# A change to a kernel

A Trainium2 kernel in Tile. Each change is traced through the code before it is run; then its result is given, and at the end why.

## The inputs

From the reference program:

~~~python
D_MODEL = 1024
BATCH = 1
SEQ = 512
DEPTH = 1
D_MIX = D_MODEL
D_CONV = D_MIX // 2
D_ATTN = D_MIX - D_CONV
CONV_WIDTH = 3
CONV_GROUPS = 8
HEAD_DIM = 64
V_DIM = 2 * HEAD_DIM
N_HEADS = D_ATTN // V_DIM
Q_WIDTH = N_HEADS * 2 * HEAD_DIM
D_IN = 3 * D_CONV + 2 * Q_WIDTH + N_HEADS * V_DIM
Q_BLOCK = 128
N_EXPERT_GROUPS = 4
EXPERTS_PER_GROUP = 8
TOP_K = 2
D_EXPERT = D_MODEL // 2
EPS = 1e-6
kernel_name = "hymba_conv_diffattn_hmoe_layer"
_drawn_inputs = setup_inputs
def setup_inputs(seed: int = 0) -> dict:
    key = jax.random.key(seed)
    ks = jax.random.split(key, 20)
    f32 = jnp.float32
    G, E, F = N_EXPERT_GROUPS, EXPERTS_PER_GROUP, D_EXPERT
    def nrm(k, shape, scale):
        return jax.random.normal(k, shape, f32) * scale
    return {
        "x": nrm(ks[0], (BATCH, SEQ, D_MODEL), 1.0),
        "attn_norm_g": 1.0 + nrm(ks[1], (DEPTH, D_MODEL), 0.02),
        "w_in": nrm(ks[2], (DEPTH, D_MODEL, D_IN), D_MODEL ** -0.5),
        "conv_w": nrm(ks[3], (DEPTH, CONV_WIDTH, D_CONV), CONV_WIDTH ** -0.5),
        "conv_out_g": 1.0 + nrm(ks[4], (DEPTH, D_CONV), 0.02),
        "q_norm_g": 1.0 + nrm(ks[5], (DEPTH, HEAD_DIM), 0.02),
        "k_norm_g": 1.0 + nrm(ks[6], (DEPTH, HEAD_DIM), 0.02),
        "lambda_q1": nrm(ks[7], (DEPTH, HEAD_DIM), 0.1),
        "lambda_k1": nrm(ks[8], (DEPTH, HEAD_DIM), 0.1),
        "lambda_q2": nrm(ks[9], (DEPTH, HEAD_DIM), 0.1),
        "lambda_k2": nrm(ks[10], (DEPTH, HEAD_DIM), 0.1),
        "attn_subln_g": 1.0 + nrm(ks[11], (DEPTH, V_DIM), 0.02),
        "w_out": nrm(ks[12], (DEPTH, D_MIX, D_MODEL), D_MIX ** -0.5),
        "ffn_norm_g": 1.0 + nrm(ks[13], (DEPTH, D_MODEL), 0.02),
        "w_router_group": nrm(ks[14], (DEPTH, D_MODEL, G), D_MODEL ** -0.5),
        "w_router_expert": nrm(ks[15], (DEPTH, D_MODEL, G * E), D_MODEL ** -0.5),
        "w_exp_gate": nrm(ks[16], (DEPTH, G, E, D_MODEL, F), D_MODEL ** -0.5),
        "w_exp_up": nrm(ks[17], (DEPTH, G, E, D_MODEL, F), D_MODEL ** -0.5),
        "w_exp_down": nrm(ks[18], (DEPTH, G, E, F, D_MODEL), F ** -0.5),
    }
def setup_inputs(seed=0):
    import zlib
    import numpy as np
    out = dict(_drawn_inputs(seed))
    spreads = {}
    factors = {'conv_out_g': 9.578,
     'q_norm_g': 2.965,
     'k_norm_g': 3.057,
     'lambda_q2': 4.067,
     'lambda_k2': 6.71,
     'attn_subln_g': 11.789,
     'lambda_q1': 8.0,
     'lambda_k1': 8.0,
     'ffn_norm_g': 5.679}
    for name, (base, spread) in spreads.items():
        noise = np.random.default_rng([zlib.crc32(name.encode()), seed]).standard_normal(out[name].shape)
        drawn = base * np.exp(spread * noise) if base else spread * noise
        out[name] = __import__('jax').numpy.asarray(drawn.astype(out[name].dtype))
    for name, factor in factors.items():
        out[name] = (out[name] * factor).astype(out[name].dtype)
    return out
~~~

## The kernel

This version passes the check below. Parts that the changes do not touch are left out, as marked.

~~~python
import math
from contextlib import ExitStack
import concourse.bass as bass
import concourse.tile as tile
from concourse import mybir
from concourse._compat import with_exitstack
F32 = mybir.dt.float32
F32R = mybir.dt.float32r
F16 = mybir.dt.float16
BF = mybir.dt.bfloat16
I32 = mybir.dt.int32
AF = mybir.ActivationFunctionType
OP = mybir.AluOpType
AX = mybir.AxisListType
P = 128
D = 1024
S = 512
NT = S // P
KD = D // P
NG = 4
NEG = 8
NE = NG * NEG
FE = 512
SLOTS = 64
NH = 4
HD = 64
EPS = 1e-6
# ... lines 28 to 34 stand in the diff
          ffn_norm_g, w_router_group, w_router_expert, w_exp_gate, w_exp_up, w_exp_down, out):
    nc = tc.nc
    V, A, T = nc.vector, nc.scalar, nc.tensor
    cons = ctx.enter_context(tc.tile_pool(name="cons", bufs=1))
    ring = ctx.enter_context(tc.tile_pool(name="ring", bufs=RING))
    ps_cm = tc.tile_pool(name="ps1", bufs=1, space=bass.MemoryType.PSUM)
    psum = ps_cm.__enter__()
    BANKS = {"A": 2, "K": 2, "S": 2, "T": 1, "O": 1}
    ctx.enter_context(tc.manual_schedule())
    def bank(tag, name, shape=(P, 512)):
        return psum.tile(list(shape), F32, name=name, tag=tag, bufs=BANKS[tag])
    def rtile(name, shape, dt=F32):
        return ring.tile(list(shape), dt, name=name, tag="w")
    def bc(ap, n):
        return ap.to_broadcast(n)
    c1_cm = tc.tile_pool(name="c1", bufs=1, reuse_waits="tile")
    c1 = c1_cm.__enter__()
    ws_cm = tc.tile_pool(name="ws", bufs=2, side="right", reuse_waits="tile")
    ws = ws_cm.__enter__()
    pt_cm = tc.tile_pool(name="pt", bufs=1, reuse_waits="tile")
    pt = pt_cm.__enter__()
    pq_cm = tc.tile_pool(name="pq", bufs=1, reuse_waits="tile")
# ... lines 57 to 72 left out
    def load_w(n):
        while n_loaded[0] <= min(n, len(tiles) - 1):
# ... lines 75 to 77 left out
            raws[i] = ws.tile([P, nk, ncol], F32, name="raw", tag="raw", bufs=3)
            nc.sync.dma_start(raws[i], w[0].rearrange("(k p) f -> p k f", p=P)[:, k0:k0 + nk, c0:c0 + ncol])
    def split_w(i):
        if i < N_END:
            _, k0, nk, c0, ncol = tiles[i]
            his[i] = ws.tile([P, nk, ncol], F32R, name="whi", tag="whi")
            los[i] = ws.tile([P, nk, ncol], F32R, name="wlo", tag="wlo")
            A.activation(his[i], raws[i], AF.Copy)
            if i < 4:
                split_lo(i)
            else:
                add(chain(True), 0 if i < 12 else 2, split_lo, i, key=("lo", i))
    def split_lo(i):
        V.tensor_sub(los[i], raws.pop(i), his[i].bitcast(F32))
        load_w(i + 3)
    def split(hi, lo, raw):
        A.activation(hi, raw, AF.Copy)
        V.tensor_sub(lo, raw, hi.bitcast(F32))
    def mm3(o, lh, ll, rh, rl, start, stop):
        T.matmul(o, lh, rh, start=start, stop=False)
        T.matmul(o, lh, rl, start=False, stop=False)
        T.matmul(o, ll, rh, start=False, stop=stop)
    A.preload_act_table_set("natural_log_exp_and_others")
    y = cons.tile([P, NT, D], F32, name="y")
    xr = x[0].rearrange("(c p) d -> p c d", p=P)
    ga = pq.tile([8, P], F32, name="ga")
    nc.sync.dma_start(ga, attn_norm_g.rearrange("o (k p) -> (o k) p", p=P))
    for i in range(4):
        nc.sync.dma_start(y[:, :, 256 * i:256 * i + 256], xr[:, :, 256 * i:256 * i + 256])
        if i < 3:
            load_w(i)
    jp = pq.tile([P, P], I32, name="jp")
    nc.gpsimd.iota(jp, pattern=[[1, P]], base=0, channel_multiplier=-1)
    gst = pq.tile([27, P], F32, name="gst")
    G = nc.gpsimd
    G.dma_start(gst[0:4], conv_out_g.rearrange("o (k p) -> (o k) p", p=P))
    G.dma_start(gst[4:16], conv_w.rearrange("o w (k p) -> (o w k) p", p=P))
    G.dma_start(gst[16:17], attn_subln_g)
    for r, g in ((17, q_norm_g), (18, k_norm_g)):
# ... lines 117 to 124 stand in the diff
    wr = ring.tile([P, KD, NG + NE], F32, name="wr", tag="w")
    qk_raw = {b: rtile(f"qk{b}", [P, NT, 512]) for b in range(2)}
    G.dma_start(wr[:, :, 0:NG], w_router_group[0].rearrange("(k p) g -> p k g", p=P))
    G.dma_start(wr[:, :, NG:], w_router_expert[0].rearrange("(k p) g -> p k g", p=P))
# ... lines 129 to 134 stand in the diff
    G.iota(prio32, pattern=[[-1, NE]], base=NE, channel_multiplier=0, allow_small_or_imprecise_dtypes=True)
    eidx = cons.tile([P, NE], F32, name="eidx")
    G.iota(eidx, pattern=[[1, NE]], base=0, channel_multiplier=0,
           allow_small_or_imprecise_dtypes=True)
    idf = cons.tile([P, P], F32, name="idf")
    V.tensor_scalar(idf, jp, 0.0, None, op0=OP.is_equal)
    eps = cons.tile([P, 1], F32, name="eps")
    V.memset(eps, EPS)
    def rsqrt(dst, src, scale, pool, n, via=None):
        v = pool.tile([P, n], F32, name="rv", bufs=2)
        z = pool.tile([P, n], F32, name="rz", bufs=2)
        V.tensor_scalar(v, src, scale, EPS, op0=OP.mult, op1=OP.add)
        A.activation(z, v, AF.Ln)
        A.activation(z, z, AF.Exp, scale=-0.5)
        V.scalar_tensor_tensor(v, v, -0.5, z, op0=OP.mult, op1=OP.mult)
        V.tensor_mul(v, v, z)
        V.scalar_tensor_tensor(dst, v, 1.5, z, op0=OP.add, op1=OP.mult)
    tick = [0]
    chains = []
    def chain(first=False):
        c = {"items": [], "last": tick[0]}
        chains.insert(0 if first else len(chains), c)
# ... lines 157 to 159 left out
    def emit(c):
        c["items"].pop(0)[1]()
        c["last"] = tick[0]
    def drain(n):
        for c in list(chains):
            while n and c["items"] and tick[0] - c["last"] >= c["items"][0][0]:
# ... lines 166 to 169 left out
    def upto(key):
        for c in chains:
            while any(k == key for _, _, k in c["items"]):
# ... lines 173 to 181 left out
    def fill(n):
        for _ in range(n):
            if step(gen) == 0:
                return
    gT = cons.tile([P, 35], F32, name="gT")
    pg = bank("A", "pg")
    T.transpose(pg[:, 0:8], ga, idf[0:8, 0:8])
    V.tensor_copy(gT[:, 0:8], pg[:, 0:8])
    ssq = cons.tile([P, NT, 2], F32, name="ssq")
    rstd = cons.tile([P, NT], F32, name="rstd")
    xh = [rtile(f"xh{i}", [P, 4, S], F32R) for i in range(2)]
    xl = [rtile(f"xl{i}", [P, 4, S], F32R) for i in range(2)]
    def x_transposed(k):
        p = bank("SSTO"[k % 4], "pxt", (P, NT, P))
        for c in range(NT):
            T.transpose(p[:, c], y[:, c, k * P:(k + 1) * P], idf)
        p = p.rearrange("p a b -> p (a b)")
        h, l = xh[k // 4][:, k % 4], xl[k // 4][:, k % 4]
        A.activation(h, p, AF.Copy, scale=gT[:, k:k + 1])
        V.scalar_tensor_tensor(l, p, gT[:, k:k + 1], h.bitcast(F32), op0=OP.mult, op1=OP.subtract)
# ... lines 202 to 207 left out
    blk = pt.tile([P, P], F32, name="blk")
    tri = cons.tile([P, P], BF, name="tri")
    onesb = cons.tile([P, P], BF, name="onesb")
    wrg = c1.tile([P, KD, NG + NE], F32, name="wrg")
    g_sub = cons.tile([P, 1], F32, name="g_sub")
    g_q = cons.tile([P, 1], F32, name="g_q")
    nlam = cons.tile([P, 1], F32, name="nlam")
    le2 = cons.tile([P, 2], F32, name="le2")
    g_conv = gT[:, 8:12]
# ... lines 217 to 222 stand in the diff
        G.memset(onesb, 1.0)
        G.memset(onesf, 1.0)
        G.memset(blk, 0.0)
        G.memset(blk[0:HD, 0:HD], 1.0)
        G.memset(blk[HD:P, HD:P], 1.0)
    def consts_b():
        p = bank("T", "pg2")
        T.transpose(p[:, 0:27], gst, idf[0:27, 0:27])
        V.tensor_copy(gT[:, 8:35], p[:, 0:27])
        V.tensor_scalar(g_sub, gT[:, 24:25], 1.0 - LAM0, None, op0=OP.mult)
        V.tensor_scalar(g_q, gT[:, 25:26], HD ** -0.5, None, op0=OP.mult)
    def consts_c():
        lp = lt[:, :, 0]
        V.tensor_mul(lp, lt[:, :, 0], lt[:, :, 1])
        V.tensor_reduce(le2, lp, axis=AX.X, op=OP.add)
        A.activation(le2, le2, AF.Exp)
        V.tensor_sub(nlam, le2[:, 1:2], le2[:, 0:1])
        V.tensor_scalar(nlam, nlam, LAM0, None, op0=OP.subtract)
        V.tensor_mul(wrg, wr, bc(gT[:, 27:35, None], [P, KD, NG + NE]))
    def x_squares(c):
        scr = pq.tile([P, D], F32, name="scr")
        A.activation(scr, y[:, c], AF.Square, accum_out=ssq[:, c, 0:1])
    rb = pt.tile([P, S], F32, name="rb")
    r2b = pt.tile([P, S], F32, name="r2b")
# ... lines 247 to 250 left out
    def rows_diag():
        dg.append(pq.tile([P, NT, P], F32, name="dg"))
        V.tensor_tensor(dg[0], bc(idf[:, None, :], [P, NT, P]), bc(rstd[:, :, None], [P, NT, P]), op=OP.mult)
    def rows_bcast(tag):
        p = bank(tag, "prb", (P, NT, P))
        for c in range(NT):
            T.matmul(p[:, c], onesf, dg[0][:, c], start=True, stop=True)
        p = p.rearrange("p a b -> p (a b)")
        A.activation(rb, p, AF.Copy)
        A.activation(r2b, p, AF.Square)
    def evac_qk(b, p, c):
        q = qk_raw[b][:, c]
        A.activation(q, p, AF.Copy, scale=rstd[:, c:c + 1])
    def squares_qk(b, c):
        sq = pq.tile([P, 512], F32, name="sq", bufs=2)
        A.activation(sq, qk_raw[b][:, c], AF.Square)
        V.tensor_reduce(hs[:, b, c], sq.rearrange("p (h d) -> p h d", d=HD), axis=AX.X, op=OP.add)
# ... lines 268 to 271 left out
    def dup_qk(b, m):
        d = dups[b, m] = pq.tile([P, NT, 2, HD], F32, name="dup", bufs=2)
        src = qk_raw[b][:, :, m * HD:(m + 1) * HD]
        r = hs[:, b, :, m]
        for s, eng in enumerate((G, V)):
            eng.tensor_tensor(d[:, :, s], src, bc(r[:, :, None], [P, NT, HD]), op=OP.mult)
    banks_t = {}
    def trans_qk(b, m, tag):
        p = banks_t[b, m] = bank(tag, "pst", (P, NT, P))
        d = dups.pop((b, m))
        for c in range(NT):
            T.transpose(p[:, c], d[:, c].rearrange("p a b -> p (a b)"), idf)
    def stack_qk(b, m):
        if (b, 'h') not in stack:
            stack[b, 'h'] = [rtile(f"st{b}h{i}", [P, 4, S], F32R) for i in range(2)]
            if b:
                stack[b, 'l'] = [rtile(f"st{b}l{i}", [P, 4, S], F32R) for i in range(2)]
        p = banks_t.pop((b, m)).rearrange("p a b -> p (a b)")
        h = stack[b, 'h'][m // 4][:, m % 4]
        A.activation(h, p, AF.Copy, scale=g_k if b else g_q)
        if b:
            V.scalar_tensor_tensor(stack[b, 'l'][m // 4][:, m % 4], p, g_k, h.bitcast(F32), op0=OP.mult,
                                   op1=OP.subtract)
        else:
            V.scalar_tensor_tensor(h[HD:P], p[HD:P], g_q[HD:P], h[HD:P].bitcast(F32), op0=OP.mult,
                                   op1=OP.subtract)
    def evac_v(p, c):
        if c == 0:
            vt.append(rtile("v", [P, NT, 512]))
        if c % 2:
            V.tensor_scalar(vt[0][:, c], p, rstd[:, c:c + 1], None, op0=OP.mult)
        else:
            A.activation(vt[0][:, c], p, AF.Copy, scale=rstd[:, c:c + 1])
# ... lines 305 to 367 left out
        G.tensor_tensor(l, conv[e], h.bitcast(F32), op=OP.subtract)
# ... lines 369 to 372 left out
    def stream():
        i = 0
        for b in range(3):
            banks = four(b)
            for kk in range(4):
                upto(("lo", i))
                split_w(i + 1)
                for k in range(2):
                    kg = 2 * kk + k
                    for c in range(NT):
                        ts = slice(c * P, (c + 1) * P)
# ... lines 384 to 429 left out
        def out_tile(i, jj, o, first, last):
            for j in range(2):
# ... lines 432 to 434 left out
                for c in range(NT):
                    ts = slice(c * P, (c + 1) * P)
# ... lines 437 to 475 left out
    def softmax_a(h, i):
# ... lines 477 to 479 left out
        l = pc.tile([P, 2], F32, name="l", bufs=2)
        pp = pc.tile([P, 2, S], F32, name="pp", bufs=2)
        for m in range(2):
            V.tensor_reduce(nm[:, m:m + 1], s[m][:, :n], axis=AX.X, op=OP.max, negate=True)
            A.activation(pp[:, m, :n], s[m][:, :n], AF.Exp, bias=nm[:, m:m + 1], accum_out=l[:, m:m + 1])
        att[h, i] = (pp, l)
    def softmax_b(h, i):
        n = (i + 1) * P
        pp, l = att[h, i]
        if i == 0:
            ho[h, 'c2'] = pc.tile([P, NT, 2], F32, name="hc", bufs=2)
            ho[h, 'c'] = ho[h, 'c2'][:, :, 0]
        rl = ho[h, 'c2'][:, i]
        V.reciprocal(rl, l)
        V.scalar_tensor_tensor(l[:, 1:2], l[:, 0:1], rl[:, 1:2], nlam, op0=OP.mult, op1=OP.mult)
        V.scalar_tensor_tensor(pp[:, 0, :n], pp[:, 1, :n], l[:, 1:2], pp[:, 0, :n], op0=OP.mult, op1=OP.add)
    def a_transposed(h, i):
        pp, _ = att[h, i]
        p = bank("T", "pat", (P, NT, P))
        for c in range(i + 1):
            T.transpose(p[:, c], pp[:, 0, c * P:(c + 1) * P], idf)
        aT = att[h, i] = pc.tile([P, NT, P], F32, name="aT")
        A.activation(aT[:, :i + 1], p[:, :i + 1], AF.Copy)
    def av(h, i):
        aT = att.pop((h, i))
        if i == 0:
            upto(("os", h - 1))
            ho[h] = bank("O", "pav", (P, NT, P))
            ho[h, 'r'] = pc.tile([P, NT], F32, name="ro", bufs=2)
        for c in range(i + 1):
            T.matmul(ho[h][:, i], aT[:, c], vt[0][:, c, h * P:(h + 1) * P], start=(c == 0), stop=(c == i))
    def o_squares(h, i):
        so = pc.tile([P, P], F32, name="so", bufs=2)
        A.activation(so, ho[h][:, i], AF.Square, scale=ho[h, 'c'][:, i:i + 1], accum_out=ho[h, 'r'][:, i:i + 1])
# ... lines 514 to 516 left out
    def o_scale(h):
        on = ho[h, 'n'] = pc.tile([P, NT, P], F32, name="on")
        V.tensor_mul(on, ho[h], bc(ho[h, 'r'][:, :, None], [P, NT, P]))
    def o_transposed(h):
        p = bank("T", "pot", (P, NT, P))
        for i in range(NT):
            T.transpose(p[:, i], ho[h, 'n'][:, i], idf)
        p = p.rearrange("p a b -> p (a b)")
        mhj, mlj = mixed(4 + h)
        A.activation(mhj, p, AF.Copy, scale=g_sub)
        V.scalar_tensor_tensor(mlj, p, g_sub, mhj.bitcast(F32), op0=OP.mult, op1=OP.subtract)
    oc = {}
    def after_av(h, i):
        if i == 0:
            oc[h] = chain()
        add(oc[h], 1, o_squares, h, i)
        if i == NT - 1:
            add(oc[h], 1, o_norm, h)
            add(oc[h], 3, o_scale, h, key=("os", h))
            add(oc[h], 2, o_transposed, h, key=("ot", h))
# ... lines 537 to 539 left out
    pc_cm = tc.tile_pool(name="pc", bufs=1, reuse_waits="tile")
# ... lines 541 to 553 left out
        prev = u
    a_transposed(*prev)
    fill(3)
    av(*prev)
    after_av(*prev)
    fill(18)
    flush()
    pc_cm.__exit__(None, None, None)
# ... lines 562 to 567 stand in the diff
        load_w(N_END + j)
        split(w1h[:, 2 * j:2 * j + 2], w1l[:, 2 * j:2 * j + 2], raws.pop(N_END + j))
    def h_add(c, half, p):
        ys = y[:, c, half * 512:(half + 1) * 512]
        V.tensor_add(ys, ys, p)
        sq = po.tile([P, 512], F32, name="hsq")
        A.activation(sq, ys, AF.Square, accum_out=ssq[:, c, half:half + 1])
    hT = {}
    prs = []
    rc = chain()
    def h_transposed(c, hf):
        if not prs:
            prs.append(bank("A", "pr", (P, NT, NG + NE)))
        p = bank("K", "pht", (P, 4, P))
        for j in range(4):
            k = 4 * hf + j
            T.transpose(p[:, j], y[:, c, k * P:(k + 1) * P], idf)
        hT[c, hf] = po.tile([P, 4, P], F32, name="hT", bufs=2)
        A.activation(hT[c, hf], p, AF.Copy)
    def router(c, hf):
        for j in range(4):
            k = 4 * hf + j
            T.matmul(prs[0][:, c], hT[c, hf][:, j], wrg[:, k], start=(c == 0 and k == 0),
                     stop=(c == NT - 1 and k == KD - 1), skip_group_check=True)
# ... lines 592 to 607 stand in the diff
        mat = (w_exp_gate, w_exp_up)[j % 2] if j < 4 else w_exp_down
        src = mat[0].rearrange("g e a b -> (g e) a b")
        src = src[e] if isinstance(e, int) else src[bass.ds(e, 1)].rearrange("o a b -> (o a) b")
# ... lines 611 to 618 stand in the diff
        i = slot[0] % (RING + MORE)
        slot[0] += 1
        t = rtile("we", [P, *shape]) if i < RING else moe.tile([P, *shape], F32, name="wm", tag=f"wm{i}")
        nc.sync.dma_start(t, src)
        return t
    def pump(limit):
        while loaded[0] < len(pieces) and loaded[0] - consumed[0] < limit:
# ... lines 626 to 634 stand in the diff
        n = rstd[:, c:c + 1]
        v = rtt("hv", 2, bufs=2)
        z = rtt("hz", 1, bufs=2)
        V.tensor_add(v[:, 0:1], ssq[:, c, 0:1], ssq[:, c, 1:2])
        yield
        V.tensor_scalar(v[:, 0:1], v[:, 0:1], 1.0 / D, EPS, op0=OP.mult, op1=OP.add)
        A.activation(z, v[:, 0:1], AF.Ln)
        A.activation(z, z, AF.Exp, scale=-0.5)
        yield
        V.scalar_tensor_tensor(v[:, 1:2], v[:, 0:1], -0.5, z, op0=OP.mult, op1=OP.mult)
        yield
        V.tensor_mul(v[:, 0:1], v[:, 1:2], z)
# ... lines 647 to 665 stand in the diff
    oh2 = rtt("oh2", NT, NE)
    ohm = rtt("ohm", NT, NE, dt=BF)
    rm = rtt("rm", NT, 6)
    def top1(w, v, mx, mp, prio):
        V.tensor_reduce(mx, v, axis=AX.X, op=OP.max)
        yield
        V.scalar_tensor_tensor(w, v, mx, prio, op0=OP.is_equal, op1=OP.mult)
        yield
        V.tensor_reduce(mp, w, axis=AX.X, op=OP.max)
        yield
    def route(c):
        m = [rm[:, c, i:i + 1] for i in range(6)]
        w4 = rtt("w4", NG, bufs=2)
        pen = rtt("pen", NG, bufs=2)
        w32 = rtt("w32", NE, bufs=2)
        d32 = rtt("d32", NE, bufs=2)
        lg = prs[0][:, c, 0:NG]
        yield from top1(w4, lg, m[0], m[1], prio4)
        V.tensor_scalar(pen, w4, m[1], 1.0, op0=OP.is_equal, op1=OP.subtract)
        yield
        V.scalar_tensor_tensor(d32.rearrange("p (g e) -> p g e", g=NG), bc(pen[:, :, None], [P, NG, NEG]), 3.0e38,
                               prs[0][:, c, NG:].rearrange("p (g e) -> p g e", g=NG), op0=OP.mult, op1=OP.add)
        yield
        yield from top1(w32, d32, m[2], m[3], prio32)
        V.tensor_scalar(oh1[:, c], w32, m[3], None, op0=OP.is_equal)
        yield
        V.scalar_tensor_tensor(d32, oh1[:, c], -3.0e38, d32, op0=OP.mult, op1=OP.add)
        yield
        yield from top1(w32, d32, m[4], m[5], prio32)
        V.scalar_tensor_tensor(ohm[:, c], w32, m[5], oh1[:, c], op0=OP.is_equal, op1=OP.add)
        yield
    pps = []
    def positions(c):
        if not pps:
# ... lines 700 to 736 stand in the diff
            yield
    def advance(g, n):
        for _ in range(n):
            next(g, 0)
    tails = [tail(c) for c in range(NT)]
    def out_rest(c, js):
        ts = slice(c * P, (c + 1) * P)
        for j in js:
            mhj, mlj = mixed(j)
            mm3(ob[1][c], mhj[:, ts], mlj[:, ts], w1h[:, j - 4], w1l[:, j - 4], False, j == KD - 1)
    out_rest(0, (4,))
    for c in range(NT):
        out_rest(c, (5,))
        if c:
            router(c - 1, 1)
            advance(tails[c - 1], 9)
        out_rest(c, (6, 7))
# ... lines 754 to 779 stand in the diff
    pump(RING + MORE)
    def gates():
        eg4 = rtt("eg4", NT, NG)
        V.tensor_sub(dg4, prs[0][:, :, 0:NG], bc(rm[:, :, 0, None], [P, NT, NG]))
        V.tensor_sub(m2, rm[:, :, 4], rm[:, :, 2])
        V.tensor_sub(oh2, ohm, oh1)
        V.tensor_mul(dg4, dg4, bc(rstd[:, :, None], [P, NT, NG]))
        V.tensor_mul(m2, m2, rstd)
# ... lines 788 to 791 left out
        gate = rtt("gate", NT)
        V.tensor_reduce(gate, eg4, axis=AX.X, op=OP.add)
        V.reciprocal(gate, gate)
        w12 = rtt("w12", 2, NT)
        V.tensor_scalar(w12[:, 0], e2, 1.0, None, op0=OP.add)
        V.reciprocal(w12[:, 0], w12[:, 0])
        V.tensor_mul(w12[:, 0], w12[:, 0], gate)
        V.tensor_mul(w12[:, 1], w12[:, 0], e2)
# ... lines 800 to 865 stand in the diff
            V.scalar_tensor_tensor(nt, cnt, float(SLOTS * j), nt, op0=OP.is_gt, op1=OP.add)
        V.tensor_copy(inc[:, 0], nt)
        a = 0
        for sh in (1, 2, 4, 8, 16):
            V.tensor_copy(inc[:, 1 - a, 0:sh], inc[:, a, 0:sh])
            V.tensor_add(inc[:, 1 - a, sh:], inc[:, a, sh:], inc[:, a, :NE - sh])
            a = 1 - a
        V.tensor_copy(tot, inc[:, a, NE - 1:NE])
        V.memset(it, 0.0)
        return inc[:, a]
    def lt_(name, *shape, dt=F32):
        return lp.tile([P] + list(shape), dt, name=name)
    oc = out[0].rearrange("(c p) d -> p c d", p=P)
    def overflow(inc):
        n = nc.values_load(tot[0:1, 0:1], min_val=0, max_val=NE)
        with tc.For_i(0, n, 1):
            le = lt_("le", NE)
            ei = lt_("ei", 1)
            eb = lt_("eb", 1)
            V.tensor_scalar(le, inc, it, None, op0=OP.is_le)
            V.tensor_reduce(ei, le, axis=AX.X, op=OP.add)
            V.tensor_mul(le, le, nt)
            V.tensor_reduce(eb, le, axis=AX.X, op=OP.add)
            V.tensor_sub(eb, it, eb)
            V.tensor_scalar(eb, eb, 1.0, float(SLOTS), op0=OP.add, op1=OP.mult)
            V.tensor_scalar(it, it, 1.0, None, op0=OP.add)
            eint = lt_("eint", 1, dt=I32)
            V.tensor_copy(eint, ei)
            dyn = nc.sync.value_load(eint[0:1, 0:1], min_val=0, max_val=NE - 1)
            w = [load_piece(dyn, j) for j in range(6)]
# ... lines 896 to 1044 stand in the diff
        'w_exp_gate', 'w_exp_up', 'w_exp_down']
_OUTS = [((1, 512, 1024), 'float32')]
def kernel(**inputs):
    import numpy as _np
    import concourse.bacc as _bacc
    import concourse.tile as _tile
    from concourse import mybir as _mybir
    from concourse.bass_utils import run_bass_kernel_spmd as _run
    nc = _bacc.Bacc("TRN2", target_bir_lowering=False, num_devices=1)
    arrays, args = {}, []
    for name in _INS:
# ... lines 1056 to 1059 left out
        args.append(nc.dram_tensor(f"in_{name}_dram", a.shape, _mybir.dt.from_np(a.dtype), kind="ExternalInput").ap())
    for i, (shape, dtype) in enumerate(_OUTS):
        dt = _mybir.dt.from_np(_np.dtype(dtype))
        args.append(nc.dram_tensor(f"out_{i}_dram", shape, dt, kind="ExternalOutput").ap())
# ... lines 1064 to 1068 left out
~~~

## The check

Each version is built for the chip and then run in the instruction-level simulator with its race detector on. The run must end, and the outputs must be finite and agree with the reference within bounds. A version can fail by a data race, a semaphore race, a deadlock, NaN or inf, wrong values, a read of memory that it has not written, or a refusal by the build. The simulator fills memory that was never written with NaN and refuses most reads of bytes that still belong to an earlier tile. Tile gives a tile its slot at its first write; tiles of one tag take their slots in the order in which the code first writes them, while other ready work may be reordered; a deadlock over slots is found when the kernel is built.

## Change 1, to the kernel above

~~~diff
--- before.py
+++ after.py
@@ -28,7 +28,8 @@
 LAM0 = 0.8 - 0.6 * math.exp(0.0)
 RING = 16
 MORE = 1
-UP = 4096.0
+NONE = 2047
+PAIRS = NE // 2
 @with_exitstack
 def layer(ctx: ExitStack, tc: tile.TileContext, x, attn_norm_g, w_in, conv_w, conv_out_g,
           q_norm_g, k_norm_g, lambda_q1, lambda_k1, lambda_q2, lambda_k2, attn_subln_g, w_out,
@@ -117,8 +118,6 @@
         for h in range(2):
             G.dma_start(gst[r:r + 1, h * HD:(h + 1) * HD], g)
     G.dma_start(gst[19:27], ffn_norm_g.rearrange("o (k p) -> (o k) p", p=P))
-    gf = cons.tile([P, KD], F32, name="gf")
-    G.dma_start(gf, ffn_norm_g.rearrange("o (p k) -> (o p) k", k=KD))
     lt = ring.tile([P, 2, 2, HD], F32, name="lt", tag="w")
     for i, l in enumerate((lambda_q1, lambda_k1, lambda_q2, lambda_k2)):
         G.dma_start(lt[:, i // 2, i % 2, :], bass.AP(tensor=l.tensor, offset=l.offset, ap=[[0, P], [1, HD]]))
@@ -129,6 +128,9 @@
     slots = cons.tile([P, SLOTS], F32, name="slots")
     G.iota(slots, pattern=[[1, SLOTS]], base=1, channel_multiplier=0,
            allow_small_or_imprecise_dtypes=True)
+    tokcol = cons.tile([P, NT], F32, name="tokcol")
+    G.iota(tokcol, pattern=[[P, NT]], base=-NONE, channel_multiplier=1, allow_small_or_imprecise_dtypes=True)
+    tok16 = cons.tile([P, NT], F16, name="tok16")
     prio4 = cons.tile([P, NG], F32, name="prio4")
     G.iota(prio4, pattern=[[-1, NG]], base=NG, channel_multiplier=0, allow_small_or_imprecise_dtypes=True)
     prio32 = cons.tile([P, NE], F32, name="prio32")
@@ -217,6 +219,7 @@
     g_cw = gT[:, 12:24]
     g_k = gT[:, 26:27]
     def consts_a():
+        V.tensor_copy(tok16, tokcol)
         V.tensor_scalar(idb, jp, 0.0, None, op0=OP.is_equal)
         V.tensor_scalar(maskb, jp, 0.0, -3.0e38, op0=OP.is_gt, op1=OP.mult)
         V.tensor_scalar(tri, jp, 0.0, None, op0=OP.is_gt)
@@ -562,6 +565,8 @@
     pt_cm.__exit__(None, None, None)
     po_cm = tc.tile_pool(name="po", bufs=1, reuse_waits="tile")
     po = po_cm.__enter__()
+    gfb = po.tile([P, D], F32, name="gfb")
+    A.dma_start(gfb, bass.AP(tensor=ffn_norm_g.tensor, offset=ffn_norm_g.offset, ap=[[0, P], [1, D]]))
     w1h = po.tile([P, 4, 512], F32R, name="w1h")
     w1l = po.tile([P, 4, 512], F32R, name="w1l")
     def split_rest(j):
@@ -592,16 +597,19 @@
     fill(1000)
     flush()
     ws_cm.__exit__(None, None, None)
-    hp = ctx.enter_context(tc.tile_pool(name="hp", bufs=1, side="right", reuse_waits="tile"))
-    hh = hp.tile([P, NT, KD, P], F32R, name="hh")
-    hl = hp.tile([P, NT, KD, P], F16, name="hl")
     kp = ctx.enter_context(tc.tile_pool(name="kp", bufs=1, side="right", reuse_waits="tile"))
     comb = kp.tile([P, NT, NE], F32, name="comb")
     posm = kp.tile([P, NT, NE], F32, name="posm")
     cnt = kp.tile([P, NE], F32, name="cnt")
     rt_cm = tc.tile_pool(name="rt", bufs=1, side="right", reuse_waits="tile")
     rt = rt_cm.__enter__()
-    pieces = [(e, j) for e in range(NE) for j in range(6)]
+    pieces = []
+    for q in range(PAIRS):
+        pieces += [(2 * q, j) for j in range(4)]
+        if q:
+            pieces += [(2 * q - 2 + h, 4 + j) for j in range(2) for h in range(2)]
+        pieces += [(2 * q + 1, j) for j in range(4)]
+    pieces += [(NE - 2 + h, 4 + j) for j in range(2) for h in range(2)]
     loaded, consumed, slot = [0], [0], [0]
     wt = {}
     def w_src(e, j):
@@ -611,8 +619,6 @@
         if j < 4:
             return src.rearrange("(p k) f -> p k f", k=KD)[:, 4 * (j // 2):4 * (j // 2) + 4], (4, 512)
         src = src.rearrange("(p k) f -> p k f", k=4)
-        if isinstance(e, int) and e == NE - 1:
-            return src[:, :, 512 * (j - 4):512 * (j - 4) + 512], (4, 512)
         return src[:, 2 * (j - 4):2 * (j - 4) + 2], (2, 1024)
     def load_piece(e, j):
         src, shape = w_src(e, j)
@@ -626,9 +632,9 @@
             wt[pieces[loaded[0]]] = load_piece(*pieces[loaded[0]])
             loaded[0] += 1
     pump(RING - 4)
-    r4 = cons.tile([P, NT], F32, name="r4")
-    gfu = cons.tile([P, KD], F32, name="gfu")
-    V.tensor_scalar(gfu, gf, 1.0 / UP, None, op0=OP.mult)
+    dram = ctx.enter_context(tc.tile_pool(name="dram", bufs=1, space=bass.MemoryType.DRAM))
+    hrow = dram.tile([S, D], F32, name="hrow")
+    crow = dram.tile([S, NE], F32, name="crow")
     def rtt(name, *shape, dt=F32, bufs=1):
         return rt.tile([P] + list(shape), dt, name=name, bufs=bufs)
     def h_norm(c):
@@ -647,19 +653,11 @@
         yield
         V.scalar_tensor_tensor(n, v[:, 0:1], 1.5, z, op0=OP.add, op1=OP.mult)
         yield
-        V.tensor_scalar(r4[:, c:c + 1], n, UP, None, op0=OP.mult)
-        yield
-        t = po.tile([P, KD, P], F32, name="ht")
-        k = KD if c < NT - 1 else 4
-        A.activation(t, hsrc(c), AF.Copy, scale=r4[:, c:c + 1])
-        A.activation(hh[:, c], t, AF.Copy)
-        G.tensor_tensor(hl[:, c, 0:k], t[:, 0:k], hh[:, c, 0:k].bitcast(F32), op=OP.subtract)
-        yield
-    def hsrc(c):
-        return y[:, c].rearrange("p (q k) -> p k q", k=KD)
-    def h_low(c, k, n):
-        V.scalar_tensor_tensor(hl[:, c, k:k + n], hsrc(c)[:, k:k + n], r4[:, c:c + 1],
-                               hh[:, c, k:k + n].bitcast(F32), op0=OP.mult, op1=OP.subtract)
+        t = po.tile([P, KD, P], F32, name="ht", bufs=2)
+        V.scalar_tensor_tensor(t, y[:, c].rearrange("p (q k) -> p k q", k=KD), n,
+                               gfb.rearrange("p (q k) -> p k q", k=KD), op0=OP.mult, op1=OP.mult)
+        A.dma_start(hrow[c * P:(c + 1) * P, :], t.rearrange("p k q -> p (k q)"))
+        yield
     dg4 = rtt("dg4", NT, NG)
     m2 = rtt("m2", NT)
     oh1 = rtt("oh1", NT, NE)
@@ -700,37 +698,11 @@
             pps.append(bank("A", "ppos", (P, NT + 1, NE)))
         for cc in range(c + 1):
             T.matmul(pps[0][:, c], tri if cc == c else onesb, ohm[:, cc], start=(cc == 0), stop=(cc == c))
-    ohr = [None]
-    ohf = [None]
-    def one_hot_tiles(pool, n=4):
-        ohr[0] = pool.tile([P, NT, n, SLOTS], F32R, name=f"oh{n}")
-        ohf[0] = pool.tile([P, NT, n, SLOTS], F16, name=f"ohf{n}")
-    def one_hot(pos, n, c):
-        V.tensor_tensor(ohr[0][:, c, 0:n], bc(slots[:, None, :], [P, n, SLOTS]),
-                        bc(pos[:, c, :, None], [P, n, SLOTS]), op=OP.is_equal)
-        A.activation(ohf[0][:, c, 0:n], ohr[0][:, c, 0:n].bitcast(F32), AF.Copy)
     def place(c):
         V.scalar_tensor_tensor(posm[:, c], pps[0][:, c], 1.0, ohm[:, c], op0=OP.add, op1=OP.mult)
-        one_hot(posm[:, :, 0:4], 4, c)
-    gb = []
-    def gather_part(ks, cs, n, first, last):
-        for k in ks:
-            for c in cs:
-                o = gb[k // 2][:, k % 2, :n * SLOTS]
-                T.matmul(o, hh[:, c, k], ohr[0][:, c, 0:n], start=(first and k % 2 == 0 and c == cs[0]), stop=False,
-                         skip_group_check=True)
-                T.matmul(o, hl[:, c, k], ohf[0][:, c, 0:n], start=False,
-                         stop=(last and k % 2 == 1 and c == cs[-1]), skip_group_check=True)
-    xg = [None]
-    def gather_out(k2, n):
-        g, m = xg[0], n * SLOTS
-        k = 2 * k2
-        A.activation(g[:, k, :m], gb[k2][:, 0, :m], AF.Copy, scale=gfu[:, k:k + 1])
-        V.tensor_scalar(g[:, k + 1, :m], gb[k2][:, 1, :m], gfu[:, k + 1:k + 2], None, op0=OP.mult)
-    one_hot_tiles(kp)
     def tail(c):
         gn, gr = h_norm(c), route(c)
-        for g in (gn, gr, gn, gr, gr, gr, gn, gr, gn, gr, gn, gr, gn, gr, gn, gr):
+        for g in (gn, gr, gn, gr, gr, gr, gn, gr, gn, gr, gn, gr, gn, gr):
             next(g)
             yield
         for _ in gr:
@@ -754,26 +726,18 @@
         h_add(c, 1, ob[1][c])
         if c < NT - 1:
             out_rest(c + 1, (4,))
-        else:
-            gb.extend(bank(t, "pxg", (P, 2, 4 * SLOTS)) for t in "SSTO")
-            gather_part(range(2), (0,), 4, True, False)
         h_transposed(c, 1)
         if c > 1:
             positions(c - 2)
             place(c - 2)
         if c:
             advance(tails[c - 1], 50)
-    gather_part(range(2, KD), (0,), 4, True, False)
     router(NT - 1, 1)
-    gather_part(range(KD), (1,), 4, False, False)
-    advance(tails[3], 6)
     positions(NT - 2)
     place(NT - 2)
-    gather_part(range(KD), (2,), 4, False, False)
     advance(tails[3], 50)
     positions(NT - 1)
     place(NT - 1)
-    h_low(3, 4, 4)
     po_cm.__exit__(None, None, None)
     c1_cm.__exit__(None, None, None)
     moe = ctx.enter_context(tc.tile_pool(name="moe", bufs=1, reuse_waits="tile"))
@@ -800,66 +764,99 @@
         V.tensor_mul(oh1, oh1, bc(w12[:, 0, :, None], [P, NT, NE]))
         V.tensor_mul(oh2, oh2, bc(w12[:, 1, :, None], [P, NT, NE]))
         V.tensor_add(comb, oh1, oh2)
-    def gather_k2(k2, n):
-        gb[k2] = bank("B", "pxg", (P, 2, 4 * SLOTS))
-        gather_part((2 * k2, 2 * k2 + 1), range(NT), n, True, True)
-        gather_out(k2, n)
-    def gate_up(w, es, p, ks):
-        for k in ks:
-            l = xg[0][:, k, es * SLOTS:(es + 1) * SLOTS]
-            T.matmul(p[0:SLOTS], l, w[2 * (k // 4)][:, k % 4], start=(k == 0), stop=(k == KD - 1))
-            T.matmul(p[SLOTS:P], l, w[2 * (k // 4) + 1][:, k % 4], start=(k == 0), stop=(k == KD - 1))
-    def activate(p):
-        t = moe.tile([P, FE], F32, name="act")
-        sil, act = t[SLOTS:P], t[0:SLOTS].rearrange("s (c q) -> s c q", c=4)
-        A.activation(sil, p[0:SLOTS], AF.Silu)
-        V.tensor_mul(act.rearrange("s c q -> s q c"), sil.rearrange("s (q c) -> s q c", c=4),
-                     p[SLOTS:P].rearrange("s (q c) -> s q c", c=4))
-        return act
-    def spread(es):
-        p = bank("A", "pst2", (SLOTS, NT, P))
+        A.dma_start(crow.rearrange("(c p) e -> p c e", p=P), comb)
+    HS = (slice(0, SLOTS), slice(SLOTS, P))
+    vcol = kp.tile([P, PAIRS], F32, name="vcol")
+    tokrow = kp.tile([P, S], F32, name="tokrow")
+    G.iota(tokrow, pattern=[[1, S]], base=-NONE, channel_multiplier=0, allow_small_or_imprecise_dtypes=True)
+    rows, cws = {}, {}
+    def one_hot(pos, n):
+        oh = moe.tile([P, NT, n, SLOTS], F16, name="oh", tag="oh")
+        V.tensor_tensor(oh, bc(slots[:, None, None, :], [P, NT, n, SLOTS]),
+                        bc(pos[:, :, :, None], [P, NT, n, SLOTS]), op=OP.is_equal)
+        return oh.rearrange("p c n s -> p c (n s)")
+    def index(oh, v, tag):
+        m = oh.shape[-1]
+        p = bank(tag, "pi", (P, 2))
         for c in range(NT):
-            T.transpose(p[:, c], ohr[0][:, c, es].bitcast(F32), idf)
-        s = moe.tile([P, NT, P], F32R, name="S", bufs=2)
-        A.activation(s[0:SLOTS], p, AF.Copy)
-        A.activation(s[SLOTS:P], p, AF.Copy)
-        return s
-    def down_t(act):
-        p = bank("A", "pat2", (P, 4, SLOTS))
+            T.matmul(p[0:m, 0:1], oh[:, c], tok16[:, c:c + 1], start=(c == 0), stop=(c == NT - 1))
+        i = moe.tile([P, 1], I32, name="idx", tag="idx", bufs=2)
+        V.tensor_scalar(i[0:m], p[0:m, 0:1], float(NONE), None, op0=OP.add)
+        V.tensor_copy(v, p[0:m, 0:1])
+        return i
+    def fetch(i, m):
+        x = moe.tile([P, KD, P], F32, name="xr", tag="xr", bufs=2)
+        w = moe.tile([P, NE], F32, name="cw", tag="cw", bufs=3)
+        fetch_rows(x, i, m)
+        return x, w
+    def fetch_rows(x, i, m):
+        G.indirect_dma_start(out=x[0:m].rearrange("p k q -> p (k q)"), out_offset=None, in_=hrow[:, :],
+                             in_offset=bass.IndirectOffsetOnAxis(ap=i[0:m, 0:1], axis=0),
+                             bounds_check=S - 1, oob_is_err=False)
+    def fetch_gates(w, i, m):
+        G.indirect_dma_start(out=w[0:m], out_offset=None, in_=crow[:, :],
+                             in_offset=bass.IndirectOffsetOnAxis(ap=i[0:m, 0:1], axis=0),
+                             bounds_check=S - 1, oob_is_err=False)
+    def prepare(q, tag="A"):
+        i = index(one_hot(posm[:, :, 2 * q:2 * q + 2], 2), vcol[:, q:q + 1], tag)
+        rows[q], cws[q] = fetch(i, P)
+        return i
+    def turned(x, m, tag="A"):
+        xt = moe.tile([P, KD, P], F32, name="xt", tag="xt", bufs=2)
+        for k2 in range(2):
+            p = bank(tag, "pxt2", (P, 4, P))
+            for j in range(4):
+                T.transpose(p[:, j, 0:m], x[0:m, 4 * k2 + j], idf[0:m, 0:m])
+            if k2:
+                V.tensor_copy(xt[:, 4 * k2:4 * k2 + 4, 0:m], p[:, :, 0:m])
+            else:
+                A.activation(xt[:, 4 * k2:4 * k2 + 4, 0:m], p[:, :, 0:m], AF.Copy)
+        return xt
+    def gate_up(w, x, h, p):
+        for k in range(KD):
+            l = x[:, k, HS[h]]
+            T.matmul(p[HS[1 - h]], l, w[2 * (k // 4)][:, k % 4], start=(k == 0), stop=(k == KD - 1))
+            T.matmul(p[HS[h]], l, w[2 * (k // 4) + 1][:, k % 4], start=(k == 0), stop=(k == KD - 1))
+    def activate(act, p, h, w):
+        t = moe.tile([P, FE], F32, name="sil", tag="sil")
+        A.activation(t[HS[h]], p[HS[1 - h]], AF.Silu)
+        V.scalar_tensor_tensor(act[HS[h]].rearrange("s (c q) -> s q c", c=4), t[HS[h]].rearrange("s (q c) -> s q c", c=4),
+                               w, p[HS[h]].rearrange("s (q c) -> s q c", c=4), op0=OP.mult, op1=OP.mult)
+    def down_t(act, m, tag="A"):
+        p = bank(tag, "pat2", (P, 4, P))
         for c in range(4):
-            T.transpose(p[:, c], act[:, c], idf[0:SLOTS, 0:SLOTS])
-        aT = moe.tile([P, 4, SLOTS], F32, name="aT2")
-        A.activation(aT, p, AF.Copy)
+            T.transpose(p[:, c, 0:m], act[0:m, c * P:(c + 1) * P], idf[0:m, 0:m])
+        aT = moe.tile([P, 4, P], F32, name="aT2", tag="aT2")
+        A.activation(aT[:, :, 0:m], p[:, :, 0:m], AF.Copy)
         return aT
-    def down(w, aT):
-        p = bank("A", "pdn")
+    def down(ws2, aT):
+        p = [bank("D", "pdn") for _ in range(2)]
         for c in range(4):
             for hf in range(2):
-                T.matmul(p[hf * SLOTS:(hf + 1) * SLOTS], aT[:, c],
-                         w[4 + c // 2][:, c % 2, hf * 512:(hf + 1) * 512], start=(c == 0), stop=(c == 3))
+                for h in range(len(ws2)):
+                    T.matmul(p[hf][HS[h]], aT[:, c, HS[h]], ws2[h][c // 2][:, c % 2, hf * 512:(hf + 1) * 512],
+                             start=(c == 0), stop=(c == 3))
         return p
-    def down_cols(wd, aT, n):
-        p = bank("A", "pdh", (P, n // 2))
-        for c in range(4):
-            for q in range(2):
-                T.matmul(p[q * SLOTS:(q + 1) * SLOTS], aT[:, c], wd[:, c, q * n // 2:(q + 1) * n // 2],
-                         start=(c == 0), stop=(c == 3))
-        return p
-    def r_tile():
-        return moe.tile([P, 2, 512], F32R, name="R", tag="R")
-    def down_split(p, r):
-        lo, hi = slice(0, SLOTS), slice(SLOTS, P)
-        for a, hf in ((lo, 0), (hi, 1)):
-            A.activation(r[a, hf], p[a], AF.Copy)
-        for a, b, hf in ((lo, hi, 0), (hi, lo, 1)):
-            V.tensor_sub(r[b, hf], p[a], r[a, hf].bitcast(F32))
-        return r
-    def combine(s, r, col, i):
-        c, half = i % NT, i // NT
-        p = bank("B", "pcb")
-        T.matmul(p, s[:, c], r[:, half], start=True, stop=True)
-        ys = y[:, c, half * 512:(half + 1) * 512]
-        V.scalar_tensor_tensor(ys, p, col[:, c:c + 1], ys, op0=OP.mult, op1=OP.add)
+    def down_split(p, m):
+        rh = moe.tile([P, 2, 512], F32R, name="rh", tag="rh", bufs=2)
+        rl = moe.tile([P, 2, 512], F32R, name="rl", tag="rl", bufs=2)
+        for hf in range(2):
+            A.activation(rh[0:m, hf], p[hf][0:m], AF.Copy)
+            V.tensor_sub(rl[0:m, hf], p[hf][0:m], rh[0:m, hf].bitcast(F32))
+        return rh, rl
+    def select(v, m):
+        s = moe.tile([P, S], F32R, name="sel", tag="sel", bufs=2)
+        V.tensor_scalar(s[0:m], tokrow[0:m], v, None, op0=OP.is_equal)
+        return s
+    def combine(parts, m, c, hf):
+        p = bank("C", "pcb")
+        ts = slice(c * P, (c + 1) * P)
+        last = len(parts) - 1
+        for n, (s, rh, rl) in enumerate(parts):
+            T.matmul(p, s[0:m, ts], rh[0:m, hf], start=(n == 0), stop=False)
+            T.matmul(p, s[0:m, ts], rl[0:m, hf], start=False, stop=(n == last))
+        ys = y[:, c, hf * 512:(hf + 1) * 512]
+        V.tensor_add(ys, ys, p)
     def overflow_count():
         V.tensor_scalar(nt, cnt, float(SLOTS), None, op0=OP.is_gt)
         for j in range(2, S // SLOTS):
@@ -896,149 +893,95 @@
             V.tensor_scalar(le, eidx, ei, None, op0=OP.is_equal)
             t32 = lt_("t32", NT, NE)
             pcol = lt_("pcol", NT)
-            ccol = lt_("ccol", NT)
             V.tensor_mul(t32, posm, bc(le[:, None, :], [P, NT, NE]))
             V.tensor_reduce(pcol, t32, axis=AX.X, op=OP.add)
             V.tensor_scalar(pcol, pcol, eb, None, op0=OP.subtract)
-            V.tensor_mul(t32, comb, bc(le[:, None, :], [P, NT, NE]))
-            V.tensor_reduce(ccol, t32, axis=AX.X, op=OP.add)
-            one_hot_tiles(lp, 1)
+            v = lt_("v", 1)
+            i = index(one_hot(pcol[:, :, None], 1), v[0:SLOTS], "A")
+            x, cw = fetch(i, SLOTS)
+            fetch_gates(cw, i, SLOTS)
+            wcol = lt_("wcol", 1)
+            V.tensor_mul(le[0:SLOTS], le[0:SLOTS], cw[0:SLOTS])
+            V.tensor_reduce(wcol[0:SLOTS], le[0:SLOTS], axis=AX.X, op=OP.add)
+            xt = turned(x, SLOTS)
+            p = bank("G", "pgu")
+            gate_up(w, xt, 0, p)
+            act = moe.tile([P, FE], F32, name="act", tag="act", bufs=2)
+            activate(act, p, 0, wcol[0:SLOTS])
+            r = down_split(down([w[4:6]], down_t(act, SLOTS)), SLOTS)
+            s = select(v[0:SLOTS], SLOTS)
             for c in range(NT):
-                one_hot(pcol[:, :, None], 1, c)
-            xg[0] = moe.tile([P, KD, SLOTS], F32, name="xg1", tag="R")
-            for k2 in range(KD // 2):
-                gather_k2(k2, 1)
-            p = bank("G", "pgu")
-            gate_up(w, 0, p, range(KD))
-            act = activate(p)
-            s = spread(0)
-            r = down_split(down(w, down_t(act)), r_tile())
-            for i in range(2 * NT):
-                combine(s, r, ccol, i)
+                for hf in range(2):
+                    combine([(s, *r)], SLOTS, c, hf)
             nc.sync.dma_start(oc, y)
-    xg[0] = moe.tile([P, KD, 4 * SLOTS], F32, name="xg")
-    for k2 in range(KD // 2):
-        gather_part((2 * k2, 2 * k2 + 1), (3,), 4, False, True)
-        gather_out(k2, 4)
+    for _ in range(2):
+        G.memset(moe.tile([P, KD, P], F32, name="xr", tag="xr", bufs=2), 0.0)
+    for _ in range(3):
+        G.memset(moe.tile([P, NE], F32, name="cw", tag="cw", bufs=3), 0.0)
+    i0 = prepare(0)
     for cc in range(NT):
         T.matmul(pps[0][:, NT], onesb, ohm[:, cc], start=(cc == 0), stop=(cc == NT - 1))
     V.tensor_copy(cnt, pps[0][:, NT])
+    xts = {0: turned(rows.pop(0), P, "K")}
     gates()
-    w = [wt.pop((0, j)) for j in range(6)]
-    p = bank("K", "pgu")
-    gate_up(w, 0, p, range(KD))
-    act = activate(p)
-    consumed[0] += 4
-    pump(RING + MORE)
+    fetch_gates(cws[0], i0, P)
+    i1 = prepare(1)
+    fetch_gates(cws[1], i1, P)
     ps_cm.__exit__(None, None, None)
     psum = ctx.enter_context(tc.tile_pool(name="ps2", bufs=2, space=bass.MemoryType.PSUM, reuse_waits="tile"))
-    BANKS = {"G": 2, "A": 3, "B": 3}
+    BANKS = {"G": 2, "A": 2, "D": 2, "C": 2}
     rt_cm.__exit__(None, None, None)
     lp = ctx.enter_context(tc.tile_pool(name="lp", bufs=1, side="right", reuse_waits="tile"))
     nt = lp.tile([P, NE], F32, name="nt")
     inc = lp.tile([P, 2, NE], F32, name="inc")
     tot = lp.tile([P, 1], I32, name="tot")
     it = lp.tile([P, 1], F32, name="it")
-    DIRECT = 16
-    todo = {}
-    def combines(e, a, b):
-        if e in todo:
-            for i in range(a, b):
-                combine(*todo[e], comb[:, :, e], i)
-            if b == 2 * NT:
-                todo.pop(e)
-    def next_batch(e):
-        one_hot_tiles(kp)
-        for c in range(NT):
-            one_hot(posm[:, :, e + 1:e + 5], 4, c)
     def used(n):
         consumed[0] += n
         pump(RING + MORE)
-    def down_all(w, aT, s, e):
-        p = down(w, aT)
-        used(2)
-        todo[e] = (s, down_split(p, r_tile()))
-    ss = {0: spread(0)}
-    ready = (0, w, act)
-    for e in range(1, NE):
-        es = e % 4
-        last = e == NE - 1
-        if es:
-            w = [wt.pop((e, j)) for j in range(6)]
-            p = bank("G", "pgu")
-        else:
-            xg[0] = moe.tile([P, KD, 4 * SLOTS], F32, name="xg")
-            gather_k2(0, 4)
-            gather_k2(1, 4)
-            aT = down_t(ready[2])
-            combines(e - 2, 4, 6)
-            gather_k2(2, 4)
-            combines(e - 2, 6, 8)
-            down_all(ready[1], aT, ss.pop(e - 1), e - 1)
-            ready = None
-            gather_k2(3, 4)
-            w = [wt.pop((e, j)) for j in range(6)]
-            p = bank("G", "pgu")
-        for k in range(KD):
-            gate_up(w, es, p, (k,))
-            if k == 0:
-                combines(e - 2, 4, 6)
-            elif k == 1:
-                if ready:
-                    aT = down_t(ready[2])
-                combines(e - 2, 6, 8)
-            elif k == 2:
-                if ready:
-                    down_all(ready[1], aT, ss.pop(e - 1), e - 1)
-            elif k == 3:
-                used(2)
-                ss[e] = spread(es)
-            elif k == 4:
-                if es == 3 and not last:
-                    next_batch(e)
-            if e <= DIRECT and k > 4:
-                combines(e - 1, *((0, 2), (2, 3), (3, 4))[k - 5])
-            elif last and k == 3:
-                combines(e - 1, 0, 5)
-            elif e > DIRECT and k > 2:
-                if not last:
-                    combines(e - 1, *((0, 2), (2, 3), (3, 4), (4, 5), (5, 5))[k - 3])
-        act = activate(p)
-        if e > DIRECT:
-            combines(e - 1, 5, 8)
-        used(2)
-        if e == 4:
+    acts, parts = {}, {}
+    def expert(e):
+        q, h = e // 2, e % 2
+        if not h:
+            acts[q] = moe.tile([P, FE], F32, name="act", tag="act", bufs=2)
+        p = bank("G", "pgu")
+        gate_up([wt.pop((e, j)) for j in range(4)], xts[q], h, p)
+        used(4)
+        activate(acts[q], p, h, cws[q][HS[h], e:e + 1])
+    def down_pair(q, aT):
+        p = down([[wt.pop((2 * q + h, 4 + j)) for j in range(2)] for h in range(2)], aT)
+        used(4)
+        parts[q] = (select(vcol[:, q:q + 1], P), *down_split(p, P))
+    def combine_all(qs):
+        for c in range(NT):
+            for hf in range(2):
+                combine([parts[q] for q in qs], P, c, hf)
+        for q in qs:
+            parts.pop(q)
+    for q in range(PAIRS):
+        expert(2 * q)
+        if q:
+            aT = down_t(acts.pop(q - 1), P)
+        if q + 1 < PAIRS:
+            xts[q + 1] = turned(rows.pop(q + 1), P)
+        if q + 2 < PAIRS:
+            i = prepare(q + 2)
+            fetch_gates(cws[q + 2], i, P)
+        if q:
+            down_pair(q - 1, aT)
+        expert(2 * q + 1)
+        if q == 1:
             inc = overflow_count()
-        ready = (e, w, act)
-        if DIRECT <= e < NE - 1 and es < 3:
-            combines(e - 1, 4, 8)
-            down_all(w, down_t(act), ss.pop(e), e)
-            ready = None
-    s = ss.pop(NE - 1)
-    aT = down_t(act)
-    pd = [down_cols(w[4 + i], aT, 512) for i in range(2)]
-    r = r_tile()
-    yt = moe.tile([P, NT, 512], F32, name="yt", tag="xg")
-    def last_split(i):
-        down_split(pd[i], r[:, i].rearrange("p (a b) -> p a b", a=2))
-    def last_combine(i, c):
-        p = bank("G" if c == 3 else "B", "pcb")
-        ys = y[:, c, 512 * i:512 * i + 512]
-        T.matmul(p, s[:, c], r[:, i], start=True, stop=True)
-        if c < 2 + i:
-            V.scalar_tensor_tensor(ys, p, comb[:, c, NE - 1:NE], ys, op0=OP.mult, op1=OP.add)
-        else:
-            t = yt[:, c - 2 if i == 0 else 2]
-            A.activation(t, p, AF.Copy, scale=comb[:, c, NE - 1:NE])
-            G.tensor_tensor(ys, ys, t, op=OP.add)
-        nc.sync.dma_start(oc[:, c, 512 * i:512 * i + 512], ys)
-    last_split(0)
-    for c in (0, 2, 1, 3):
-        last_combine(0, c)
-        if c == 0:
-            last_split(1)
-    for c in (0, 3, 1, 2):
-        last_combine(1, c)
+        if q and q % 2 == 0:
+            combine_all((q - 2, q - 1))
+        elif q == PAIRS - 1:
+            combine_all((q - 1,))
+    q = PAIRS - 1
+    down_pair(q, down_t(acts.pop(q), P))
+    for c in range(NT):
+        for hf in range(2):
+            combine([parts[q]], P, c, hf)
+            nc.sync.dma_start(oc[:, c, 512 * hf:512 * hf + 512], y[:, c, 512 * hf:512 * hf + 512])
     overflow(inc)
 _INS = ['x', 'attn_norm_g', 'w_in', 'conv_w', 'conv_out_g', 'q_norm_g', 'k_norm_g', 'lambda_q1', 'lambda_k1',
         'lambda_q2', 'lambda_k2', 'attn_subln_g', 'w_out', 'ffn_norm_g', 'w_router_group', 'w_router_expert',
~~~

### Trace

1. The diff, hunk by hunk.
 - Constants: `UP` goes; `NONE = 2047` and `PAIRS = 16` arrive.
 - Preamble: `gf` goes. `tokcol` [P,4] F32, `tok16` [P,4] F16 and the copy in `consts_a` arrive.
 - Pool `po`: `gfb` [P,1024] is loaded on the ACT queue.
 - Pool `hp` goes; `pieces` is reordered by pairs; the last expert's special down shape goes.
 - DRAM tiles `hrow` and `crow` arrive; `r4` and `gfu` go.
 - `h_norm` writes normalised rows to `hrow`; `ht` gets bufs=2; `tail` loses two entries.
 - The router loop loses its gather matmuls and the banks `SSTO` taken for them.
 - New helpers: `one_hot`, `index`, `fetch`, `prepare`, `turned`, a paired `gate_up`, `activate`, `down`, `combine`.
 - Overflow body rewritten on these helpers.
 - Memsets of tags `xr` and `cw`; `prepare(0)` before `gates()`; ps2 banks G2 A2 D2 C2; a new pair loop.

2. Index numbers. `tokcol` is 128c + p - 2047, so -2047 to -1536, integers below 2048 in size and exact in F16. A filled slot yields token - 2047, and adding 2047 restores the token. An empty slot yields 0, index 2047, beyond `bounds_check=S - 1`. `select` compares with `tokrow`, -2047 to -1536, never 0, so an empty slot selects nothing. `slots` starts at 1 and `posm` is 0 for unselected tokens. Closed.

3. Does `tail` run a generator dry? `h_norm` now yields after the add, the Ln/Exp group, the -0.5 op, the mul, the write of `n`, and the DMA: six. The new tuple holds `gn` at places 1, 3, 7, 9, 11, 13: six. `route` yields 14 times and the tuple takes 8, the rest by `for _ in gr`. Closed.

4. Layouts. `t[p,k,q]` holds feature 8q+k; `turned` transposes chunk k so partition q holds that feature, matching `"(p k) f -> p k f"` with k=8. `act` at c*128+q holds column 4q+c, matching the down weights. Closed by those rearranges.

5. `gate_up` and `activate`. For h=0, gate goes to p[64:128] and up to p[0:64]; for h=1 they swap. The two groups in a bank stand in different quadrants, and the Trainium skill (PSUM) makes zero regions per bank and quadrant, so each `start` clears only its own half. The vector op has one PSUM input, `p[HS[h]]`; `t`, the scalar `w` and the output all start in the same quadrant. Closed.

6. Pieces order. q=0: (0,0..3), (1,0..3). q=1: (2,0..3), (0,4),(1,4),(0,5),(1,5), (3,0..3). The loop consumes expert 2q, then `down_pair(q-1)`, then expert 2q+1, with `used(4)` each time. The list ends with (30,4),(31,4),(30,5),(31,5), which matches the tail. Closed.

7. Skipped rows. Each `xr` and `cw` slot is memset before `fetch`, but `fetch` takes a new tile in the slot and the indirect DMA skips rows whose index is 2047. Those rows keep the memset zeros or an older row. Values stay finite and are multiplied by a zero select. Whether the simulator counts skipped rows as still belonging to the earlier tile is not shown by the printed lines; this remains possible, not certain.

8. Space in `po`. `w1h`, `w1l` 16384, `hsq` 2048, `hT` 4096, `ht` 8192, `gfb` 4096: 34816, up from 26624. `ring` is 131072. If `ws` uses 4096-byte tiles (the `tiles` list is left out), it is 7*4096 = 28672. Printed `cons` tiles come to about 18172 and `wrg` to 1152. The sum is about 213884 against about 208 KiB. That overruns only if a pool reserves its whole extent from opening; `ht` is first written after `ws` exits. The tile sizes and that builder behaviour are not shown, so this is a risk only.

9. PSUM banks around `prepare(0)`. In ps1 `BANKS` gives "A" two slots. `h_transposed` takes one with `prs.append(bank("A", "pr", ...))`. `positions` takes the other with `pps.append(bank("A", "ppos", ...))`. Both stay live:
 - `gates()` reads `prs[0][:, :, 0:NG]`;
 - `T.matmul(pps[0][:, NT], onesb, ohm[:, cc], ...)` and `V.tensor_copy(cnt, pps[0][:, NT])` use `pps`.

10. Is a third "A" tile written while both are live? `i0 = prepare(0)` stands before the count matmuls and before `gates()`. Its default is `tag="A"`, so `index` runs `p = bank("A", "pi", (P, 2))` and writes it on TensorE at once. The call for `turned` passes "K"; this one passes nothing. The removed code wrote no "A" tile between `positions` and the end of ps1; its gather used "SSTO" and its first expert "K".

11. Following the waits. The `pi` matmul needs the slot of `prs` or `pps`.
 - Slot of `prs`: freed after the VectorE `tensor_sub` into `dg4` in `gates()`. In VectorE order that op stands behind `V.tensor_scalar(i[0:m], p[0:m, 0:1], ...)` and `V.tensor_copy(v, ...)`, which wait for the `pi` matmul.
 - Slot of `pps`: freed after the count matmuls and the `cnt` copy. In TensorE order those matmuls stand behind the `pi` matmul itself, and the copy stands behind the two reads of `pi`.
 Either way the wait closes on itself.

12. Could reordering break the circle? The `dg4` subtraction reads `prs` and `rm`, and the count matmuls read `onesb` and `ohm`, so data alone would let them go first. But the whole body is inside `ctx.enter_context(tc.manual_schedule())`, whose name says that the written order is kept; the Trainium skill (PSUM) also has VectorE as strict FIFO and matmuls completing in program order, so the queues themselves cannot undo it. The suspicion stands, short of the scheduler moving the later readers ahead.

13. Remaining places, briefly. `prepare(1)` follows `gates()`, so its "A" tile finds the slots freed. `turned(..., "K")` takes two "K" banks, both idle by then. In the loop "A" is used by `down_t`, `turned` and `index`, each evacuated in written order. ps2 has 2+2+2+2 = 8 banks. In `combine` the start flag falls on the first part and the stop flag on the last, over a whole bank. Closed.

14. Weighing. The slot cycle at `prepare(0)` follows from written order and is found at build. The `po` sum and the ownership of skipped rows are possible faults resting on behaviour not shown. The arithmetic of the new method holds. The forecast is that the build finds the third "A" tile waiting for `prs` and `pps`, whose last users stand behind it: a deadlock.

Verdict before the run: it deadlocks (chance of passing: 15 in 100).

### Result

The version was refused by the build.

~~~text
ValueError: Not enough space for pool "po" with 34 kb per partition, max_allocated=0 in MemoryType.SB. There was 32.75 kb per partition left
  Pool allocated at kernel.py:567
  line 1008, in kernel: layer(tc, *args)
~~~

## Trying a fix

Step 8 found this: its 34816 bytes are the message's 34 kb for `po`, against 32.75 kb left. The second `ht` buffer, set off by the change, must go: 4 kb covers the 1.25 kb gap. Steps 9 to 11 give the reason for `prepare(0, "K")`, mended too.

~~~diff
--- before.py
+++ after.py
@@ -654,5 +654,5 @@
         V.scalar_tensor_tensor(n, v[:, 0:1], 1.5, z, op0=OP.add, op1=OP.mult)
         yield
-        t = po.tile([P, KD, P], F32, name="ht", bufs=2)
+        t = po.tile([P, KD, P], F32, name="ht")
         V.scalar_tensor_tensor(t, y[:, c].rearrange("p (q k) -> p k q", k=KD), n,
                                gfb.rearrange("p (q k) -> p k q", k=KD), op0=OP.mult, op1=OP.mult)
@@ -919,5 +919,5 @@
     for _ in range(3):
         G.memset(moe.tile([P, NE], F32, name="cw", tag="cw", bufs=3), 0.0)
-    i0 = prepare(0)
+    i0 = prepare(0, "K")
     for cc in range(NT):
         T.matmul(pps[0][:, NT], onesb, ohm[:, cc], start=(cc == 0), stop=(cc == NT - 1))
~~~

`po` falls to 30 kb. The next `ht` waits only for the previous row DMA, issued earlier on ACT, so no circle arises. With "K", `pi` leaves `prs` and `pps` alone; two earlier "K" tiles are already evacuated. The printed `moe` tiles come to about 53.5 kb, which likely fits beside `kp` and `rt` once `ws`, `po` and `c1` close. The main remaining risk is how the simulator treats rows skipped by the indirect DMA. Chance of passing: 66 in 100.

The patched version passed the check.

The patched version passes the simulator check; it was not run on a chip. Dropping one `ht` buffer cures the space fault, but "must go" is too strong: `hT` with one buffer would save 2 KiB, also above the 1.25 KiB gap, though no run tried that. The patch gives up letting the next `ht` be written while the previous row DMA still reads. No run made the `ht` edit with `prepare(0)` left on "A", so the need for the second edit is not proven.

## Why change 1 failed

The rule, taken from the message, is that a pool's whole extent must fit in what the pools already allocated leave, whenever its tiles are first written. Before the change `ht` had one buffer and `gfb` did not exist, so `po` held 26624 bytes. The change adds 4 KiB for each. Taking back the second buffer leaves 30720 bytes, `gfb` included, and that fits.

On a chip. The build refuses this version, so no program exists and nothing reaches a chip.

The trace in hindsight. Step 8 held the cause: it summed `po` rightly and found a total about 1,000 bytes over, from the printed tiles and an assumed size for `ws`, where the message gives a gap of 1280. It then set this aside: "That overruns only if a pool reserves its whole extent from opening; `ht` is first written after `ws` exits." That a later first write relieves a pool was assumed. In the code `po_cm.__enter__()` stands before `ws_cm.__exit__(None, None, None)`, so `ws` is open when `po` is placed.

The verdict rested instead on steps 9 to 12, the third "A" tile. The build stopped at `po`, so no run showed that deadlock, and step 12 leans on the name `manual_schedule`. The patched version takes the pattern away with `prepare(0, "K")`; its pass does not tell whether the pattern would have deadlocked. It does show that the skipped rows of step 7 raise no objection in the check.

To carry over. When a change adds a tile or a buffer to a pool opened while others are still open, add up the whole pool beside every pool open at that point, and do not discount tiles that are first written later. Do the same sum for each pool that is opened before the grown one closes.
